# A change to a kernel

A Trainium2 kernel in Tile for eight cores. Each change is traced through the code before it is run; then its result is given, and at the end why.

## The inputs

From the reference program:

~~~python
D_MODEL = 1024
BATCH = 1
SEQ = 256
DEPTH = 1
CHUNK = 64
NORM_EPS = 1e-6
SSM_D_INNER = 2 * D_MODEL
SSM_HEAD_DIM = 64
SSM_HEADS = SSM_D_INNER // SSM_HEAD_DIM
SSM_GROUPS = 4
SSM_STATE = 128
SSM_CONV = 4
SSM_XBC = SSM_D_INNER + 2 * SSM_GROUPS * SSM_STATE
ATT_HEADS = 16
ATT_HEAD_DIM = 64
ATT_WIDTH = ATT_HEADS * ATT_HEAD_DIM
KV_LATENT = 256
IDX_HEADS = 8
IDX_HEAD_DIM = 64
TOPK_MAX = 256
Q_BLOCK = 128
MOE_GROUPS = 4
MOE_EXPERTS = 8
MOE_TOPK = 2
MOE_FF = 256
N_BRANCHES = 2
IN_SIZES = (SSM_D_INNER, SSM_XBC, SSM_HEADS, ATT_WIDTH, KV_LATENT,
            IDX_HEADS * IDX_HEAD_DIM, IDX_HEAD_DIM, IDX_HEADS, N_BRANCHES * D_MODEL)
IN_TOTAL = 9064
kernel_name = "hybrid_ssd_dsa_hmoe_block"
~~~

The reference program's inputs, by name, type and shape, before any split over the cores:

~~~text
x: bfloat16 [1, 256, 1024]
norm_mix_g: bfloat16 [1, 1024]
w_in: bfloat16 [1, 1024, 9064]
conv_w: bfloat16 [1, 4, 3072]
conv_b: bfloat16 [1, 3072]
dt_bias: bfloat16 [1, 32]
a_log: bfloat16 [1, 32]
d_skip: bfloat16 [1, 32]
ssm_norm_g: bfloat16 [1, 2048]
kv_norm_g: bfloat16 [1, 256]
w_uk: bfloat16 [1, 16, 256, 64]
w_uv: bfloat16 [1, 16, 256, 64]
gate_b: bfloat16 [1, 2, 1024]
w_branch_ssm: bfloat16 [1, 2048, 1024]
w_branch_att: bfloat16 [1, 1024, 1024]
w_out: bfloat16 [1, 1024, 1024]
norm_ffn_g: bfloat16 [1, 1024]
w_group: bfloat16 [1, 1024, 4]
b_group: bfloat16 [1, 4]
w_router: bfloat16 [1, 4, 1024, 8]
b_router: bfloat16 [1, 4, 8]
w_e1: bfloat16 [1, 4, 8, 1024, 256]
w_e3: bfloat16 [1, 4, 8, 1024, 256]
w_e2: bfloat16 [1, 4, 8, 256, 1024]
norm_final_g: bfloat16 [1024]
~~~

## The kernel

This version passes the check below. Parts that the changes do not touch are left out, as marked.

~~~python
import numpy as np
import concourse.bass as bass
from concourse import mybir
BF = mybir.dt.bfloat16
F32 = mybir.dt.float32
F16 = mybir.dt.float16
A = mybir.AluOpType
ACT = mybir.ActivationFunctionType
AX = mybir.AxisListType
EPS = 1e-6
CORES = ("core_a", "core_b", "hbm")
O_Z, O_XS, O_B, O_C, O_DT, O_Q = 0, 2048, 4096, 4608, 5120, 5152
O_CKV, O_QI, O_KI, O_WI, O_G0, O_G1 = 6176, 6432, 6944, 7008, 7016, 8040
def input_shard_spec():
    return {
        "w_branch_ssm": (None, None, CORES),
        "w_branch_att": (None, None, CORES),
        "w_out": (None, None, CORES),
        "w_uk": (None, CORES, None, None),
        "w_uv": (None, CORES, None, None),
        "a_log": (None, CORES),
        "d_skip": (None, CORES),
# ... lines 23 to 31 left out
def _tables():
    f = np.float32
    ident = np.eye(128, dtype=f)
    p = np.arange(128)
    sumhead = (p[:, None] % 32 == np.arange(32)[None, :]).astype(f)
    iota = np.broadcast_to(np.arange(64, dtype=f)[None, :], (128, 64))
    t1 = np.concatenate([ident, sumhead, iota, np.ones((128, 128), f)], 1)
    t2 = np.zeros((8, 128, 19), f)
    vis = np.zeros((8, 32, 256), f)
    own = np.zeros((8, 128, 32), np.float16)
    k = np.arange(256)
    for c in range(8):
        for hh in range(2):
# ... lines 45 to 53 left out
        for i in range(16):
            own[c, 16 * c + i, i] = 1
    sel = np.zeros((4, 4, 128), f)
    for h in range(4):
        sel[h, h] = 1
    h16 = np.float16
# ... lines 60 to 62 left out
    t0 = p[:, None]
    dist = np.concatenate([np.abs(t0 - np.arange(128)[None]), np.abs(t0 + 128 - k[None])], 1).astype(h16)
    rps = (p[:, None] % 16 == np.arange(32)[None, :]).astype(h16)
    t3 = np.concatenate([np.eye(128, dtype=h16), tri, maskx, dist, rps, np.ones((128, 128), h16)], 1)
    return t1, t2, vis, own, sel, t3
def kernel(tc, ins, outs):
    nc = tc.nc
    out = outs[0]
    t1, t2, vis_t, own_t, sel_t, t3 = _tables()
    d_t1 = nc.inline_tensor(t1, "c_t1")
    d_t2 = nc.inline_tensor(t2, "c_t2")
    d_vis = nc.inline_tensor(vis_t, "c_vis")
    d_own = nc.inline_tensor(own_t, "c_own")
    d_sel = nc.inline_tensor(sel_t, "c_sel")
    d_t3 = nc.inline_tensor(t3, "c_t3")
    with tc.sbuf_pool(name="sb", bufs=1) as sb, tc.psum_pool(name="ps", bufs=8) as pp:
        def T(shape, dt, name, tag=None):
            return sb.tile(shape, dt, name=name, tag=tag or name)
        def P(name="ps", shape=(128, 512), dt=F32):
            return pp.tile(list(shape), dt, name=name, tag="ps")
        pid = nc.sync.partition_id()
        pida = nc.scalar.partition_id()
# ... lines 85 to 87 left out
        wA = T([128, 8, 128], BF, "wA", "wA2")
        wB = T([128, 8, 68], BF, "wB")
        w_in = ins["w_in"][0]
        def win(dst, off, n, stride):
            nc.sync.dma_start(
                out=dst, in_=w_in[:, bass.ds(pid * stride + off, n)].rearrange("(k p) c -> p k c", p=128))
        nc.gpsimd.memset(wA[:, :, 64:96], 0.0)
        ident = T([128, 352], F32, "tab1")
        nc.scalar.dma_start(out=ident[:], in_=d_t1[:, :])
        win(wA[:, :, 0:64], O_QI, 64, 64)
        win(wA[:, :, 64:65], O_WI, 1, 1)
        win(wA[:, :, 96:112], O_CKV, 16, 16)
        win(wA[:, :, 112:128], O_CKV + 128, 16, 16)
        nc.sync.dma_start(out=wB[:, :, 0:64], in_=w_in[:, O_KI:O_KI + 64].rearrange("(k p) c -> p k c", p=128))
        win(wB[:, :, 64:68], O_DT, 4, 4)
        gm = T([128, 8], BF, "gm")
        nc.scalar.dma_start(out=gm[:], in_=ins["norm_mix_g"][0].rearrange("(k p) -> p k", p=128))
        tab2 = T([128, 19], F32, "tab2")
        nc.scalar.dma_start(out=tab2[:], in_=d_t2[bass.ds(pida, 1), :, :].rearrange("o p f -> (o p) f"))
        cwx = T([128, 2, 4], BF, "cwx")
        cwb = T([128, 2, 4], BF, "cwb")
        cbr = T([1, 512], BF, "cbr")
        gq = nc.scalar
        gidx = pida // 2
        conv_w, conv_b = ins["conv_w"][0], ins["conv_b"]
        for kk in range(4):
            gq.dma_start(out=cwx[:, :, kk], in_=conv_w[kk, bass.ds(pida * 256, 256)].rearrange("(p j) -> p j", j=2))
            for b in range(2):
                gq.dma_start(out=cwb[:, b, kk:kk + 1],
                             in_=conv_w[kk, bass.ds(gidx * 128 + 2048 + 512 * b, 128)].rearrange("(p o) -> p o", o=1))
        gq.dma_start(out=cbr[:, 0:256], in_=conv_b[:, bass.ds(pida * 256, 256)])
        for b in range(2):
            gq.dma_start(out=cbr[:, 256 + 128 * b:384 + 128 * b], in_=conv_b[:, bass.ds(gidx * 128 + 2048 + 512 * b, 128)])
        dtb = T([128, 2], BF, "dtb")
        gq.dma_start(out=dtb[64:68, 0:1], in_=ins["dt_bias"][0].rearrange("(p o) -> p o", o=1))
        gq.dma_start(out=dtb[64:68, 1:2], in_=ins["a_log"][0].rearrange("(p o) -> p o", o=1))
        sel = T([128, 4, 128], F32, "sel")
        gq.dma_start(out=sel[64:68, :, :], in_=d_sel[:, :, :])
        wBC = T([128, 8, 256], BF, "wBC", "wBC4")
        wXS = T([128, 8, 256], BF, "wXS", "wXS4")
        wZ = T([128, 8, 256], BF, "wZ")
        wQ = T([128, 8, 128], BF, "wQ", "wQ2")
        wG = T([128, 8, 256], BF, "wG")
# ... lines 131 to 134 left out
        vis = T([32, 256], F32, "vis")
        nc.sync.dma_start(out=vis[:], in_=d_vis[bass.ds(pid, 1), :, :].rearrange("o p f -> (o p) f"))
        tab3 = T([128, 1184], F16, "tab3")
        nc.sync.dma_start(out=tab3[:], in_=d_t3[:, :])
        wuk = T([128, 2, 2, 64], BF, "wuk")
        wuv = T([128, 2, 2, 64], BF, "wuv")
        for h in range(2):
            nc.sync.dma_start(out=wuk[:, :, h, :], in_=ins["w_uk"][0, h].rearrange("(j p) d -> p j d", p=128))
            nc.sync.dma_start(out=wuv[:, :, h, :], in_=ins["w_uv"][0, h].rearrange("(j p) d -> p j d", p=128))
        win(wQ[:], O_Q, 128, 128)
        win(wZ[:], O_Z, 256, 256)
        gkv = T([128, 2], BF, "gkv")
        gq.dma_start(out=gkv[:], in_=ins["kv_norm_g"][0].rearrange("(j p) -> p j", p=128))
        dsk = T([128, 1], BF, "dsk")
        for h in range(4):
            gq.dma_start(out=dsk[32 * h:32 * h + 32, 0:1], in_=ins["d_skip"][0:1, h:h + 1].broadcast_to([32, 1]))
        ngs = T([128, 2], BF, "ngs")
        gq.dma_start(out=ngs[:], in_=ins["ssm_norm_g"][0].rearrange("(p j) -> p j", j=2))
        gb = T([128, 2], BF, "gb")
        gq.dma_start(out=gb[:], in_=ins["gate_b"][0].rearrange("j p -> p j"))
        win(wG[:, :, 0:128], O_G0, 128, 128)
        win(wG[:, :, 128:256], O_G1, 128, 128)
        xo = T([128, 2, 128], BF, "xo")
        nc.sync.dma_start(out=xo[:], in_=ins["x"][0][:, bass.ds(pid * 128, 128)].rearrange("(j p) c -> p j c", p=128))
        wbs = T([128, 8, 256], BF, "wbs")
        nc.sync.dma_start(out=wbs[:], in_=ins["w_branch_ssm"][0].rearrange("(r p j) c -> p r (j c)", r=8, j=2))
        wba = T([128, 8, 128], BF, "wba")
        nc.sync.dma_start(out=wba[:], in_=ins["w_branch_att"][0].rearrange("(r p) c -> p r c", p=128))
        wo = T([128, 8, 128], BF, "wo")
        nc.sync.dma_start(out=wo[:], in_=ins["w_out"][0].rearrange("(r p) c -> p r c", p=128))
        wr = T([128, 36], BF, "wr")
        gq.dma_start(out=wr[:, 0:4], in_=ins["w_group"][0])
        gq.dma_start(out=wr[:, 4:36].rearrange("p (g e) -> p g e", g=4), in_=ins["w_router"][0].rearrange("g p e -> p g e"))
        gfo = T([128, 1], BF, "gfo")
        gq.dma_start(out=gfo[:], in_=ins["norm_ffn_g"][0, bass.ds(pida * 128, 128)].rearrange("(p o) -> p o", o=1))
        gff = T([128, 8], BF, "gff")
        gq.dma_start(out=gff[:], in_=ins["norm_ffn_g"][0].rearrange("(k p) -> p k", p=128))
        rb = T([128, 36], BF, "rb")
        gq.dma_start(out=rb[:, 0:4], in_=ins["b_group"][0:1, :].broadcast_to([128, 4]))
        gq.dma_start(out=rb[:, 4:36], in_=ins["b_router"][0:1].rearrange("o g e -> o (g e)").broadcast_to([128, 32]))
        own = T([128, 32], F16, "own")
        nc.sync.dma_start(out=own[:], in_=d_own[bass.ds(pid, 1), :, :].rearrange("o p f -> (o p) f"))
        gfin = T([64, 1024], BF, "gfin")
        nc.sync.dma_start(out=gfin[:], in_=ins["norm_final_g"].rearrange("(o f) -> o f", o=1).broadcast_to([64, 1024]))
        we = T([128, 4, 8, 512], BF, "we")
        w2 = T([128, 4, 2, 1024], BF, "w2")
        for e in range(4):
            nc.sync.dma_start(out=we[:, e, :, 0:256], in_=ins["w_e1"][0, 0, e].rearrange("(k p) f -> p k f", p=128))
            nc.sync.dma_start(out=we[:, e, :, 256:512], in_=ins["w_e3"][0, 0, e].rearrange("(k p) f -> p k f", p=128))
        for e in range(4):
            nc.sync.dma_start(out=w2[:, e], in_=ins["w_e2"][0, 0, e].rearrange("(k p) f -> p k f", p=128))
        identf = ident[:, 0:128]
        sumhead = ident[:, 128:160]
        iota = ident[:, 160:224]
        onesf = ident[:, 224:352]
        id16, tri, maskx = tab3[:, 0:128], tab3[:, 128:256], tab3[:, 256:640]
        dist, rps, ones16 = tab3[:, 640:1024], tab3[:, 1024:1056], tab3[:, 1056:1184]
        mh = T([128, 8], F32, "mh")
        nc.gpsimd.memset(mh[:], -0.5)
        e_c = T([128, 1], F32, "e_c")
# ... lines 195 to 199 left out
        yr = T([128, 8, 2, 256], F16, "yr")
        ar = T([128, 8, 256], F16, "ar")
        mr = T([128, 8, 256], F16, "mr")
        x1r = T([128, 8, 2, 128], F16, "x1r")
        lgr = T([128, 8, 80], F32, "lgr")
        por = T([128, 2, 1024], BF, "por")
        oall = T([128, 2, 1024], BF, "oall")
        with tc.collective(
# ... lines 208 to 210 left out
        ) as cc:
            S = list(cc.sems)
            def bc(sem, pairs, acquire, repeat=None, rearrange=None):
                inc = 0
                for dst, src in pairs:
                    kw = {"repeat": repeat} if repeat else {"rearrange": rearrange}
                    inc += cc.remote_dma_broadcast_einops(dst, src, remote_sem=sem, **kw)
                cc.wait_inc(sem, inc, acquire=[acquire])
# ... lines 219 to 228 left out
            nc.vector.tensor_scalar(hn[:, 0, :], xt[:, 0, :], rsx[:, 0:1], None, A.mult)
            nc.scalar.activation(hn[:, 1, :], xt[:, 1, :], ACT.Copy, scale=rsx[:, 1:2])
            gmf = T([128, 8], F32, "gmf")
            nc.gpsimd.tensor_copy(gmf[:], gm[:])
# ... lines 233 to 240 left out
            def proj(wtile, M, both, name):
                ps = P(name, (128, 256))
                n = 16 if both else 8
                i = 0
                for part in ([hi, lo] if both else [hi]):
                    for k in range(8):
                        nc.tensor.matmul(ps[0:M, :], lhsT=wtile(k), rhs=part[:, k, :], start=(i == 0), stop=(i == n - 1))
                        i += 1
                return ps
            psA = proj(lambda k: wA[:, k, :], 128, True, "psA")
            mA = T([128, 256], F32, "mA")
            nc.vector.tensor_copy(mA[0:65, :], psA[0:65, :])
# ... lines 253 to 256 left out
            psB = proj(lambda k: wB[:, k, :], 68, True, "psB")
# ... lines 258 to 304 left out
            cwf = T([128, 4, 4], F32, "cwf")
            nc.gpsimd.tensor_copy(cwf[:, 0:2, :], cwx[:])
            nc.gpsimd.tensor_copy(cwf[:, 2:4, :], cwb[:])
            dg = T([128, 4, 4, 128], BF, "dg")
            for c in range(4):
                for kk in range(4):
                    nc.gpsimd.tensor_scalar(dg[:, c, kk, :], identf, cwf[:, c, kk:kk + 1], None, A.mult)
            u = T([128, 4, 259], F16, "u")
            nc.gpsimd.memset(u[:, :, 0:3], 0.0)
            onesb = T([1, 256], BF, "onesb")
            nc.gpsimd.memset(onesb[:], 1.0)
            lhs = [lambda k: wXS[:, k, 0::2], lambda k: wXS[:, k, 1::2],
                   lambda k: wBC[:, k, 0:128], lambda k: wBC[:, k, 128:256]]
            bias = [cbr[:, 0:256:2], cbr[:, 1:256:2], cbr[:, 256:384], cbr[:, 384:512]]
            cv = T([128, 4, 256], F16, "cv")
            th = T([128, 6, 256], F16, "th")
            for c in (2, 3, 0, 1):
# ... lines 322 to 324 left out
                nc.tensor.matmul(pc[:], lhsT=bias[c], rhs=onesb[:], start=True, stop=False)
# ... lines 326 to 348 left out
            for s in range(2):
                for j in range(2):
                    nc.vector.tensor_tensor(
                        xd[:, s, j, :].rearrange("p (h q) -> p h q", h=4),
                        pxt[:, (s * 2 + j) * 128:(s * 2 + j + 1) * 128].rearrange("p (h q) -> p h q", h=4),
                        dct[:, 0, s, :].unsqueeze(2).broadcast_to([128, 4, 32]), A.mult)
            zy = T([128, 2, 2, 256], F32, "zy", "lo4")
            zs, yz = zy[:, 0], zy[:, 1]
            for j in range(2):
                ps = proj(lambda k: wZ[:, k, j::2], 128, False, "pz")
                nc.scalar.activation(th[:, 4 + j, :], ps[:], ACT.Tanh, scale=0.5)
                nc.vector.scalar_tensor_tensor(zs[:, j, :], th[:, 4 + j, :], 1.0, ps[:], A.add, A.mult)
            dskf = T([128, 3], F32, "dskf")
            nc.gpsimd.tensor_copy(dskf[:, 0:1], dsk[:])
            nc.gpsimd.tensor_copy(dskf[:, 1:3], ngs[:])
            yds = T([128, 2, 2, 256], F32, "yds", "xt4")
            yd, ysq = yds[:, 0], yds[:, 1]
            for j in range(2):
                py = P("py", (128, 256))
                for h in range(4):
                    nc.tensor.matmul(py[32 * h:32 * h + 32, :], lhsT=xd[:, 0, j, 32 * h:32 * h + 32], rhs=wd[:, h, 0:256],
                                     start=True, stop=False, tile_position=(0, 32 * h), skip_group_check=True)
                for h in range(4):
                    nc.tensor.matmul(py[32 * h:32 * h + 32, 128:256], lhsT=xd[:, 1, j, 32 * h:32 * h + 32],
                                     rhs=wd[:, h, 256:384], start=False, stop=True, tile_position=(0, 32 * h),
                                     skip_group_check=True)
                nc.vector.scalar_tensor_tensor(yd[:, j, :], cv[:, j, :], dskf[:, 0:1], py[:], A.mult, A.add)
# ... lines 376 to 392 left out
            nc.gpsimd.tensor_tensor(rsy[:], ssg[:], mh[:, 0:2], A.pow)
            def colbcast(rs, name):
                dgr = T([128, 2, 128], F32, name, "dgr")
                for t in range(2):
                    nc.vector.tensor_scalar(dgr[:, t, :], identf, rs[:, t:t + 1], None, A.mult)
                pb = P("pb", (128, 256))
                nc.tensor.matmul(pb[:], lhsT=onesf, rhs=dgr[:].rearrange("p t f -> p (t f)"), start=True, stop=True)
                return pb
            pb = colbcast(rsy, "dgy")
            y16 = T([128, 2, 256], F16, "y16")
            for j in range(2):
                nc.vector.scalar_tensor_tensor(y16[:, j, :], yz[:, j, :], dskf[:, 1 + j:2 + j], pb[:], A.mult, A.mult)
# ... lines 405 to 419 left out
            gkf = T([128, 2], F32, "gkf")
            nc.gpsimd.tensor_copy(gkf[:], gkv[:])
# ... lines 422 to 481 left out
            nc.gpsimd.tensor_scalar(gbf[:], gb[:], 0.5, None, A.mult)
# ... lines 483 to 494 left out
            gfof = T([128, 1], F32, "gfof")
            nc.gpsimd.tensor_copy(gfof[:], gfo[:])
            nc.gpsimd.tensor_scalar(wrf[:], wr[:], gfof[:, 0:1], None, A.mult)
            pbs = P("pbs", (128, 256))
            for r in range(8):
                for j in range(2):
                    nc.tensor.matmul(pbs[:], lhsT=wbs[:, r, j * 128:(j + 1) * 128], rhs=yr[:, r, j, :],
# ... lines 502 to 534 left out
            L = T([128, 2, 40], F32, "L")
# ... lines 536 to 616 left out
            gfff = T([128, 8], F32, "gfff")
            nc.gpsimd.tensor_copy(gfff[:], gff[:])
            idb = T([128, 128], BF, "idb")
            nc.gpsimd.tensor_copy(idb[:], identf)
            part = T([128, 2, 1024], BF, "part", "wXS4")
            def experts(rd):
# ... lines 623 to 649 left out
                GT = T([128, 2, 256], F16, "GT")
                hT = T([128, 2, 2, 128], BF, "hT")
                ob = T([128, 2, 1024], BF, "ob", "wBC4")
                for q in range(2):
                    ph = P("ph", (128, 512))
                    for k in range(8):
                        for e in range(2):
                            nc.tensor.matmul(ph[64 * e:64 * e + 64, :], lhsT=xs[:, k, (2 * q + e) * 64:(2 * q + e) * 64 + 64],
                                             rhs=we[:, 2 * q + e, k, :], start=(k == 0), stop=(k == 7),
                                             tile_position=(0, 64 * e), skip_group_check=True)
                    pgt = P("pgt", (128, 256), F16)
                    for j in range(2):
                        nc.tensor.transpose(pgt[:, j * 128:(j + 1) * 128],
                                            Sg[:, 4 * j + 2 * q:4 * j + 2 * q + 2, :].rearrange("p e s -> p (e s)"), id16)
                    nc.scalar.copy(GT[:, q, :], pgt[:])
                    tht = T([128, 256], F32, "tht%d" % q)
                    nc.scalar.activation(tht[:], ph[:, 0:256], ACT.Tanh, scale=0.5)
                    hs = T([128, 256], F32, "hs%d" % q)
                    nc.vector.scalar_tensor_tensor(hs[:], tht[:], 1.0, ph[:, 0:256], A.add, A.mult)
                    hid = T([128, 256], BF, "hid%d" % q)
                    nc.vector.tensor_tensor(hid[:], hs[:], ph[:, 256:512], A.mult)
# ... lines 671 to 685 left out
                for hf in range(2):
# ... lines 687 to 704 left out
            rpsb = T([128, 32], BF, "rpsb")
            nc.gpsimd.tensor_copy(rpsb[:], rps)
            pf = [P("pf", (64, 512)) for _ in range(2)]
            for hf in range(2):
                for j in range(2):
                    nc.tensor.matmul(pf[hf][32 * j:32 * j + 32, :], lhsT=own[:], rhs=x1r[:, 4 * hf:4 * hf + 4, j, :],
                                     start=True, stop=False, tile_position=(0, 32 * j), skip_group_check=True)
                for j in range(2):
                    nc.tensor.matmul(pf[hf][32 * j:32 * j + 32, :], lhsT=rpsb[:], rhs=por[:, j, hf * 512:(hf + 1) * 512],
                                     start=False, stop=True, tile_position=(0, 32 * j), skip_group_check=True)
            sf = T([64, 2], F32, "sf")
            for hf in range(2):
                nc.scalar.activation(junk[0:64, hf * 512:(hf + 1) * 512], pf[hf][:], ACT.Square, accum_out=sf[:, hf:hf + 1])
            sft = T([64, 1], F32, "sft")
            nc.vector.tensor_tensor(sft[:], sf[:, 0:1], sf[:, 1:2], A.add)
            nc.vector.tensor_scalar(sft[:], sft[:], 1.0 / 1024, EPS, A.mult, A.add)
            rsf = T([64, 1], F32, "rsf")
            nc.gpsimd.tensor_tensor(rsf[:], sft[:], mh[0:64, 0:1], A.pow)
            of = T([64, 1024], BF, "of")
            for hf in range(2):
                nc.vector.scalar_tensor_tensor(of[:, hf * 512:(hf + 1) * 512], pf[hf][:], rsf[:, 0:1],
                                               gfin[:, hf * 512:(hf + 1) * 512], A.mult, A.mult)
            bc(S[10], [(oall[:, 0, :], of[0:16, :]), (oall[:, 1, :], of[32:48, :])], oall[:], repeat="R p f -> S (R p) f")
            for j in range(2):
                nc.sync.dma_start(out=out[0, j * 128:(j + 1) * 128, :], in_=oall[:, j, :])
~~~

## The check

Each version is built for the chip and then run in the instruction-level simulator with its race detector on. The run must end, and the outputs must be finite and agree with the reference within bounds. A version can fail by a data race, a semaphore race, a deadlock, NaN or inf, wrong values, a read of memory that it has not written, or a refusal by the build. The simulator fills memory that was never written with NaN and refuses most reads of bytes that still belong to an earlier tile. Tile gives a tile its slot at its first write; tiles of one tag take their slots in the order in which the code first writes them, while other ready work may be reordered; a deadlock over slots is found when the kernel is built.

## Change 1, to the kernel above

~~~diff
--- before.py
+++ after.py
@@ -35,10 +35,10 @@
     p = np.arange(128)
     sumhead = (p[:, None] % 32 == np.arange(32)[None, :]).astype(f)
     iota = np.broadcast_to(np.arange(64, dtype=f)[None, :], (128, 64))
-    t1 = np.concatenate([ident, sumhead, iota, np.ones((128, 128), f)], 1)
+    t1 = np.concatenate([ident, sumhead, iota, np.ones((128, 128), f), (p[:, None] % 32 == p[None, :] % 32).astype(f)], 1)
     t2 = np.zeros((8, 128, 19), f)
     vis = np.zeros((8, 32, 256), f)
-    own = np.zeros((8, 128, 32), np.float16)
+    own = np.zeros((8, 128, 64), np.float16)
     k = np.arange(256)
     for c in range(8):
         for hh in range(2):
@@ -52,7 +52,7 @@
                 t = j * 128 + 16 * c + i
                 vis[c, j * 16 + i] = np.where(k < (t // 64 + 1) * 64, 0.0, -1e30)
         for i in range(16):
-            own[c, 16 * c + i, i] = 1
+            own[c, 16 * c + i, i] = own[c, 16 * c + i, 48 + i] = 1
     sel = np.zeros((4, 4, 128), f)
     for h in range(4):
         sel[h, h] = 1
@@ -62,7 +62,9 @@
     maskx = np.concatenate([mask, np.zeros((128, 128), h16), mask], 1)
     t0 = p[:, None]
     dist = np.concatenate([np.abs(t0 - np.arange(128)[None]), np.abs(t0 + 128 - k[None])], 1).astype(h16)
-    rps = (p[:, None] % 16 == np.arange(32)[None, :]).astype(h16)
+    r16 = (p[:, None] % 16 == np.arange(16)[None, :]).astype(h16)
+    z16 = np.zeros_like(r16)
+    rps = np.concatenate([r16, z16, z16, r16], 1)
     t3 = np.concatenate([np.eye(128, dtype=h16), tri, maskx, dist, rps, np.ones((128, 128), h16)], 1)
     return t1, t2, vis, own, sel, t3
 def kernel(tc, ins, outs):
@@ -92,7 +94,7 @@
             nc.sync.dma_start(
                 out=dst, in_=w_in[:, bass.ds(pid * stride + off, n)].rearrange("(k p) c -> p k c", p=128))
         nc.gpsimd.memset(wA[:, :, 64:96], 0.0)
-        ident = T([128, 352], F32, "tab1")
+        ident = T([128, 480], F32, "tab1")
         nc.scalar.dma_start(out=ident[:], in_=d_t1[:, :])
         win(wA[:, :, 0:64], O_QI, 64, 64)
         win(wA[:, :, 64:65], O_WI, 1, 1)
@@ -100,31 +102,29 @@
         win(wA[:, :, 112:128], O_CKV + 128, 16, 16)
         nc.sync.dma_start(out=wB[:, :, 0:64], in_=w_in[:, O_KI:O_KI + 64].rearrange("(k p) c -> p k c", p=128))
         win(wB[:, :, 64:68], O_DT, 4, 4)
-        gm = T([128, 8], BF, "gm")
-        nc.scalar.dma_start(out=gm[:], in_=ins["norm_mix_g"][0].rearrange("(k p) -> p k", p=128))
-        tab2 = T([128, 19], F32, "tab2")
-        nc.scalar.dma_start(out=tab2[:], in_=d_t2[bass.ds(pida, 1), :, :].rearrange("o p f -> (o p) f"))
-        cwx = T([128, 2, 4], BF, "cwx")
-        cwb = T([128, 2, 4], BF, "cwb")
-        cbr = T([1, 512], BF, "cbr")
-        gq = nc.scalar
-        gidx = pida // 2
-        conv_w, conv_b = ins["conv_w"][0], ins["conv_b"]
-        for kk in range(4):
-            gq.dma_start(out=cwx[:, :, kk], in_=conv_w[kk, bass.ds(pida * 256, 256)].rearrange("(p j) -> p j", j=2))
-            for b in range(2):
-                gq.dma_start(out=cwb[:, b, kk:kk + 1],
-                             in_=conv_w[kk, bass.ds(gidx * 128 + 2048 + 512 * b, 128)].rearrange("(p o) -> p o", o=1))
-        gq.dma_start(out=cbr[:, 0:256], in_=conv_b[:, bass.ds(pida * 256, 256)])
+        pidg = nc.gpsimd.partition_id()
+        prm = T([48, 128], BF, "prm")
+        nc.gpsimd.memset(prm[:], 0.0)
+        gq = nc.gpsimd
+        gidx = pidg // 2
+        conv_w, conv_b = ins["conv_w"][0], ins["conv_b"][0]
+        gq.dma_start(out=prm[0:8, :], in_=ins["norm_mix_g"][0].rearrange("(k p) -> k p", p=128))
         for b in range(2):
-            gq.dma_start(out=cbr[:, 256 + 128 * b:384 + 128 * b], in_=conv_b[:, bass.ds(gidx * 128 + 2048 + 512 * b, 128)])
+            gq.dma_start(out=prm[32 + 4 * b:36 + 4 * b, :], in_=conv_w[:, bass.ds(gidx * 128 + 2048 + 512 * b, 128)])
+            gq.dma_start(out=prm[42 + b:43 + b, :], in_=ins["conv_b"][:, bass.ds(gidx * 128 + 2048 + 512 * b, 128)])
+        for b in range(2):
+            gq.dma_start(out=prm[24 + 4 * b:28 + 4 * b, :], in_=conv_w[:, bass.ds(pidg * 256 + 128 * b, 128)])
+        gq.dma_start(out=prm[40:42, :], in_=conv_b[bass.ds(pidg * 256, 256)].rearrange("(j p) -> j p", j=2))
+        gq.dma_start(out=prm[8:16, :], in_=ins["norm_ffn_g"][0].rearrange("(k p) -> k p", p=128))
+        gq.dma_start(out=prm[16:18, :], in_=ins["kv_norm_g"][0].rearrange("(k p) -> k p", p=128))
+        gq.dma_start(out=prm[18:20, :], in_=ins["gate_b"][0])
+        gq.dma_start(out=prm[20:22, :], in_=ins["ssm_norm_g"][0].rearrange("(j p) -> j p", j=2))
+        gq.dma_start(out=prm[22:23, :], in_=ins["norm_ffn_g"][:, bass.ds(pidg * 128, 128)])
         dtb = T([128, 2], BF, "dtb")
         gq.dma_start(out=dtb[64:68, 0:1], in_=ins["dt_bias"][0].rearrange("(p o) -> p o", o=1))
         gq.dma_start(out=dtb[64:68, 1:2], in_=ins["a_log"][0].rearrange("(p o) -> p o", o=1))
-        sel = T([128, 4, 128], F32, "sel")
-        gq.dma_start(out=sel[64:68, :, :], in_=d_sel[:, :, :])
+        wXS = T([128, 8, 256], BF, "wXS", "wXS4")
         wBC = T([128, 8, 256], BF, "wBC", "wBC4")
-        wXS = T([128, 8, 256], BF, "wXS", "wXS4")
         wZ = T([128, 8, 256], BF, "wZ")
         wQ = T([128, 8, 128], BF, "wQ", "wQ2")
         wG = T([128, 8, 256], BF, "wG")
@@ -134,61 +134,67 @@
         win(wXS[:], O_XS, 256, 256)
         vis = T([32, 256], F32, "vis")
         nc.sync.dma_start(out=vis[:], in_=d_vis[bass.ds(pid, 1), :, :].rearrange("o p f -> (o p) f"))
-        tab3 = T([128, 1184], F16, "tab3")
+        sel = T([128, 4, 128], F32, "sel")
+        nc.sync.dma_start(out=sel[64:68, :, :], in_=d_sel[:, :, :])
+        tab2 = T([128, 19], F32, "tab2")
+        nc.sync.dma_start(out=tab2[:], in_=d_t2[bass.ds(pid, 1), :, :].rearrange("o p f -> (o p) f"))
+        tab3 = T([128, 1216], F16, "tab3")
         nc.sync.dma_start(out=tab3[:], in_=d_t3[:, :])
+        late = []
+        def ld(o, i):
+            late.append(nc.sync.dma_start(out=o, in_=i))
+        def lwin(dst, off, n):
+            ld(dst, w_in[:, bass.ds(pid * n + off, n)].rearrange("(k p) c -> p k c", p=128))
+        lwin(wZ[:], O_Z, 256)
         wuk = T([128, 2, 2, 64], BF, "wuk")
         wuv = T([128, 2, 2, 64], BF, "wuv")
+        lwin(wQ[:], O_Q, 128)
         for h in range(2):
-            nc.sync.dma_start(out=wuk[:, :, h, :], in_=ins["w_uk"][0, h].rearrange("(j p) d -> p j d", p=128))
-            nc.sync.dma_start(out=wuv[:, :, h, :], in_=ins["w_uv"][0, h].rearrange("(j p) d -> p j d", p=128))
-        win(wQ[:], O_Q, 128, 128)
-        win(wZ[:], O_Z, 256, 256)
-        gkv = T([128, 2], BF, "gkv")
-        gq.dma_start(out=gkv[:], in_=ins["kv_norm_g"][0].rearrange("(j p) -> p j", p=128))
-        dsk = T([128, 1], BF, "dsk")
-        for h in range(4):
-            gq.dma_start(out=dsk[32 * h:32 * h + 32, 0:1], in_=ins["d_skip"][0:1, h:h + 1].broadcast_to([32, 1]))
-        ngs = T([128, 2], BF, "ngs")
-        gq.dma_start(out=ngs[:], in_=ins["ssm_norm_g"][0].rearrange("(p j) -> p j", j=2))
-        gb = T([128, 2], BF, "gb")
-        gq.dma_start(out=gb[:], in_=ins["gate_b"][0].rearrange("j p -> p j"))
-        win(wG[:, :, 0:128], O_G0, 128, 128)
-        win(wG[:, :, 128:256], O_G1, 128, 128)
+            ld(wuk[:, :, h, :], ins["w_uk"][0, h].rearrange("(j p) d -> p j d", p=128))
+            ld(wuv[:, :, h, :], ins["w_uv"][0, h].rearrange("(j p) d -> p j d", p=128))
+        dsk = T([128, 2], BF, "dsk")
+        for h in range(2):
+            gq.dma_start(out=dsk[64 * h:64 * h + 64, :], in_=ins["d_skip"][0:1, h::2].broadcast_to([64, 2]))
+        lwin(wG[:, :, 0:128], O_G0, 128)
+        lwin(wG[:, :, 128:256], O_G1, 128)
+        wbs = T([128, 8, 2, 128], BF, "wbs")
+        ld(wbs[:], ins["w_branch_ssm"][0].rearrange("(r j p) c -> p r j c", r=8, j=2))
         xo = T([128, 2, 128], BF, "xo")
-        nc.sync.dma_start(out=xo[:], in_=ins["x"][0][:, bass.ds(pid * 128, 128)].rearrange("(j p) c -> p j c", p=128))
-        wbs = T([128, 8, 256], BF, "wbs")
-        nc.sync.dma_start(out=wbs[:], in_=ins["w_branch_ssm"][0].rearrange("(r p j) c -> p r (j c)", r=8, j=2))
+        ld(xo[:], ins["x"][0][:, bass.ds(pid * 128, 128)].rearrange("(j p) c -> p j c", p=128))
         wba = T([128, 8, 128], BF, "wba")
-        nc.sync.dma_start(out=wba[:], in_=ins["w_branch_att"][0].rearrange("(r p) c -> p r c", p=128))
+        ld(wba[:], ins["w_branch_att"][0].rearrange("(r p) c -> p r c", p=128))
         wo = T([128, 8, 128], BF, "wo")
-        nc.sync.dma_start(out=wo[:], in_=ins["w_out"][0].rearrange("(r p) c -> p r c", p=128))
+        ld(wo[:], ins["w_out"][0].rearrange("(r p) c -> p r c", p=128))
         wr = T([128, 36], BF, "wr")
         gq.dma_start(out=wr[:, 0:4], in_=ins["w_group"][0])
         gq.dma_start(out=wr[:, 4:36].rearrange("p (g e) -> p g e", g=4), in_=ins["w_router"][0].rearrange("g p e -> p g e"))
-        gfo = T([128, 1], BF, "gfo")
-        gq.dma_start(out=gfo[:], in_=ins["norm_ffn_g"][0, bass.ds(pida * 128, 128)].rearrange("(p o) -> p o", o=1))
-        gff = T([128, 8], BF, "gff")
-        gq.dma_start(out=gff[:], in_=ins["norm_ffn_g"][0].rearrange("(k p) -> p k", p=128))
         rb = T([128, 36], BF, "rb")
         gq.dma_start(out=rb[:, 0:4], in_=ins["b_group"][0:1, :].broadcast_to([128, 4]))
         gq.dma_start(out=rb[:, 4:36], in_=ins["b_router"][0:1].rearrange("o g e -> o (g e)").broadcast_to([128, 32]))
-        own = T([128, 32], F16, "own")
-        nc.sync.dma_start(out=own[:], in_=d_own[bass.ds(pid, 1), :, :].rearrange("o p f -> (o p) f"))
-        gfin = T([64, 1024], BF, "gfin")
-        nc.sync.dma_start(out=gfin[:], in_=ins["norm_final_g"].rearrange("(o f) -> o f", o=1).broadcast_to([64, 1024]))
+        own = T([128, 64], F16, "own")
+        gq.dma_start(out=own[:], in_=d_own[bass.ds(pidg, 1), :, :].rearrange("o p f -> (o p) f"))
+        gfin = T([128, 256], BF, "gfin")
+        for q in range(4):
+            gq.dma_start(out=gfin[32 * q:32 * q + 32, :],
+                         in_=ins["norm_final_g"][256 * q:256 * q + 256].rearrange("(o f) -> o f", o=1).broadcast_to([32, 256]))
         we = T([128, 4, 8, 512], BF, "we")
         w2 = T([128, 4, 2, 1024], BF, "w2")
+        nlate = len(late)
         for e in range(4):
-            nc.sync.dma_start(out=we[:, e, :, 0:256], in_=ins["w_e1"][0, 0, e].rearrange("(k p) f -> p k f", p=128))
-            nc.sync.dma_start(out=we[:, e, :, 256:512], in_=ins["w_e3"][0, 0, e].rearrange("(k p) f -> p k f", p=128))
+            ld(we[:, e, :, 0:256], ins["w_e1"][0, 0, e].rearrange("(k p) f -> p k f", p=128))
+            ld(we[:, e, :, 256:512], ins["w_e3"][0, 0, e].rearrange("(k p) f -> p k f", p=128))
         for e in range(4):
-            nc.sync.dma_start(out=w2[:, e], in_=ins["w_e2"][0, 0, e].rearrange("(k p) f -> p k f", p=128))
+            ld(w2[:, e], ins["w_e2"][0, 0, e].rearrange("(k p) f -> p k f", p=128))
+        SYNC = mybir.DependencyInfo(mybir.DependencyClass.Sync, mybir.DependencyReason.DATA)
+        for i in range(2, len(late)):
+            tc.add_manual_dep(late[i].ins, late[i - (2 if i < nlate else 1)].ins.name, SYNC, reason="bounded queue")
         identf = ident[:, 0:128]
         sumhead = ident[:, 128:160]
         iota = ident[:, 160:224]
         onesf = ident[:, 224:352]
+        qsum = ident[:, 352:480]
         id16, tri, maskx = tab3[:, 0:128], tab3[:, 128:256], tab3[:, 256:640]
-        dist, rps, ones16 = tab3[:, 640:1024], tab3[:, 1024:1056], tab3[:, 1056:1184]
+        dist, rps, ones16 = tab3[:, 640:1024], tab3[:, 1024:1088], tab3[:, 1088:1216]
         mh = T([128, 8], F32, "mh")
         nc.gpsimd.memset(mh[:], -0.5)
         e_c = T([128, 1], F32, "e_c")
@@ -203,7 +209,7 @@
         x1r = T([128, 8, 2, 128], F16, "x1r")
         lgr = T([128, 8, 80], F32, "lgr")
         por = T([128, 2, 1024], BF, "por")
-        oall = T([128, 2, 1024], BF, "oall")
+        oall = T([128, 8, 256], BF, "oall")
         with tc.collective(
             replica_groups=[list(range(8))],
             shared_outs=[b[:] for b in (qx, call, am, ssr, yr, ar, mr, x1r, lgr, por, oall)],
@@ -228,8 +234,15 @@
             hn = T([128, 2, 1024], F32, "hn", "hn8")
             nc.vector.tensor_scalar(hn[:, 0, :], xt[:, 0, :], rsx[:, 0:1], None, A.mult)
             nc.scalar.activation(hn[:, 1, :], xt[:, 1, :], ACT.Copy, scale=rsx[:, 1:2])
-            gmf = T([128, 8], F32, "gmf")
-            nc.gpsimd.tensor_copy(gmf[:], gm[:])
+            idb = T([128, 128], BF, "idb")
+            nc.vector.tensor_copy(idb[:], identf)
+            pprm = P("pprm", (128, 48), BF)
+            nc.tensor.transpose(pprm[:], prm[:], idb[0:48, 0:48])
+            pcol = T([128, 48], F32, "pcol")
+            nc.vector.tensor_copy(pcol[:], pprm[:])
+            gmf = pcol[:, 0:8]
+            cbm = T([128, 4], F32, "cbm")
+            nc.vector.tensor_copy(cbm[:], pcol[:, 40:44])
             hi = T([128, 8, 256], F16, "hi")
             lo = T([128, 8, 256], F16, "lo", "lo4")
             for k in range(8):
@@ -238,6 +251,14 @@
                     nc.tensor.transpose(pt[:, j * 128:(j + 1) * 128], hn[:, j, k * 128:(k + 1) * 128], identf)
                 nc.scalar.activation(hi[:, k, :], pt[:], ACT.Copy, scale=gmf[:, k:k + 1])
                 nc.vector.scalar_tensor_tensor(lo[:, k, :], pt[:], gmf[:, k:k + 1], hi[:, k, :], A.mult, A.subtract)
+            dg = T([128, 4, 5, 128], BF, "dg")
+            for (c0, eng) in ((2, nc.vector), (0, nc.gpsimd)):
+                o = 24 if c0 == 0 else 32
+                for jj in range(2):
+                    eng.tensor_tensor(dg[:, c0 + jj, 0:4, :], idb[:].unsqueeze(1).broadcast_to([128, 4, 128]),
+                                      pcol[:, o + 4 * jj:o + 4 * jj + 4].unsqueeze(2).broadcast_to([128, 4, 128]), A.mult)
+            nc.gpsimd.tensor_tensor(dg[:, :, 4, :], idb[:].unsqueeze(1).broadcast_to([128, 4, 128]),
+                                    cbm[:].unsqueeze(2).broadcast_to([128, 4, 128]), A.mult)
             def proj(wtile, M, both, name):
                 ps = P(name, (128, 256))
                 n = 16 if both else 8
@@ -247,14 +268,21 @@
                         nc.tensor.matmul(ps[0:M, :], lhsT=wtile(k), rhs=part[:, k, :], start=(i == 0), stop=(i == n - 1))
                         i += 1
                 return ps
-            psA = proj(lambda k: wA[:, k, :], 128, True, "psA")
+            psA = P("psA", (128, 256))
+            psB = P("psB", (128, 256))
+            for k in range(8):
+                for i, part in enumerate((hi, lo)):
+                    st, sp = (k == 0 and i == 0), (k == 7 and i == 1)
+                    nc.tensor.matmul(psA[:], lhsT=wA[:, k, :], rhs=part[:, k, :], start=st, stop=sp)
+                    nc.tensor.matmul(psB[0:68, :], lhsT=wB[:, k, :], rhs=part[:, k, :], start=st, stop=sp)
             mA = T([128, 256], F32, "mA")
-            nc.vector.tensor_copy(mA[0:65, :], psA[0:65, :])
+            evA = nc.vector.tensor_copy(mA[0:65, :], psA[0:65, :])
+            for i in range(2):
+                tc.add_manual_dep(late[i].ins, evA.ins.name, SYNC, reason="index exchange first")
             c16 = T([128, 256], F16, "c16")
             nc.scalar.copy(c16[96:128, :], psA[96:128, :])
             bc(S[0], [(qx[:], mA[0:65, :].rearrange("p (j t) -> p j t", j=2))], qx[:], rearrange="R p j (S i) -> S p R j i")
             bc(S[1], [(call[:, 0, :], c16[96:112, :]), (call[:, 1, :], c16[112:128, :])], call[:], repeat="R p f -> S (R p) f")
-            psB = proj(lambda k: wB[:, k, :], 68, True, "psB")
             kT = T([128, 256], F32, "kT")
             nc.scalar.copy(kT[0:64, :], psB[0:64, :])
             dtbf = T([128, 2], F32, "dtbf")
@@ -302,27 +330,19 @@
             mk = T([32, 256], BF, "mk")
             nc.vector.tensor_scalar(mk[:], sc[:], -1e38, 1e30, A.is_gt, A.mult)
             bc(S[2], [(am[:, 0, :], mk[0:16, :]), (am[:, 1, :], mk[16:32, :])], am[:], repeat="R p f -> S (R p) f")
-            cwf = T([128, 4, 4], F32, "cwf")
-            nc.gpsimd.tensor_copy(cwf[:, 0:2, :], cwx[:])
-            nc.gpsimd.tensor_copy(cwf[:, 2:4, :], cwb[:])
-            dg = T([128, 4, 4, 128], BF, "dg")
-            for c in range(4):
-                for kk in range(4):
-                    nc.gpsimd.tensor_scalar(dg[:, c, kk, :], identf, cwf[:, c, kk:kk + 1], None, A.mult)
             u = T([128, 4, 259], F16, "u")
             nc.gpsimd.memset(u[:, :, 0:3], 0.0)
-            onesb = T([1, 256], BF, "onesb")
+            onesb = T([128, 256], BF, "onesb")
             nc.gpsimd.memset(onesb[:], 1.0)
-            lhs = [lambda k: wXS[:, k, 0::2], lambda k: wXS[:, k, 1::2],
+            lhs = [lambda k: wXS[:, k, 0:128], lambda k: wXS[:, k, 128:256],
                    lambda k: wBC[:, k, 0:128], lambda k: wBC[:, k, 128:256]]
-            bias = [cbr[:, 0:256:2], cbr[:, 1:256:2], cbr[:, 256:384], cbr[:, 384:512]]
             cv = T([128, 4, 256], F16, "cv")
             th = T([128, 6, 256], F16, "th")
             for c in (2, 3, 0, 1):
                 ps = proj(lhs[c], 128, False, "pxb")
                 nc.scalar.copy(u[:, c, 3:259], ps[:])
                 pc = P("pc", (128, 256))
-                nc.tensor.matmul(pc[:], lhsT=bias[c], rhs=onesb[:], start=True, stop=False)
+                nc.tensor.matmul(pc[:], lhsT=dg[:, c, 4, :], rhs=onesb[:], start=True, stop=False)
                 for kk in range(4):
                     nc.tensor.matmul(pc[:], lhsT=dg[:, c, kk, :], rhs=u[:, c, kk:kk + 256], start=False, stop=(kk == 3))
                 nc.scalar.activation(th[:, c, :], pc[:], ACT.Tanh, scale=0.5)
@@ -347,32 +367,30 @@
                     nc.tensor.transpose(pxt[:, (s * 2 + j) * 128:(s * 2 + j + 1) * 128], cv[:, j, s * 128:(s + 1) * 128], id16)
             xd = T([128, 2, 2, 128], F16, "xd")
             for s in range(2):
-                for j in range(2):
-                    nc.vector.tensor_tensor(
-                        xd[:, s, j, :].rearrange("p (h q) -> p h q", h=4),
-                        pxt[:, (s * 2 + j) * 128:(s * 2 + j + 1) * 128].rearrange("p (h q) -> p h q", h=4),
-                        dct[:, 0, s, :].unsqueeze(2).broadcast_to([128, 4, 32]), A.mult)
+                nc.vector.tensor_tensor(
+                    xd[:, s].rearrange("p j (h q) -> p (j h) q", h=2),
+                    pxt[:, s * 256:(s + 1) * 256].rearrange("p (h q) -> p h q", h=4),
+                    dct[:, 0, s, :].unsqueeze(2).broadcast_to([128, 4, 64]), A.mult)
             zy = T([128, 2, 2, 256], F32, "zy", "lo4")
             zs, yz = zy[:, 0], zy[:, 1]
             for j in range(2):
-                ps = proj(lambda k: wZ[:, k, j::2], 128, False, "pz")
+                ps = proj(lambda k: wZ[:, k, j * 128:(j + 1) * 128], 128, False, "pz")
                 nc.scalar.activation(th[:, 4 + j, :], ps[:], ACT.Tanh, scale=0.5)
                 nc.vector.scalar_tensor_tensor(zs[:, j, :], th[:, 4 + j, :], 1.0, ps[:], A.add, A.mult)
-            dskf = T([128, 3], F32, "dskf")
-            nc.gpsimd.tensor_copy(dskf[:, 0:1], dsk[:])
-            nc.gpsimd.tensor_copy(dskf[:, 1:3], ngs[:])
+            dskf = T([128, 2], F32, "dskf")
+            nc.gpsimd.tensor_copy(dskf[:], dsk[:])
             yds = T([128, 2, 2, 256], F32, "yds", "xt4")
             yd, ysq = yds[:, 0], yds[:, 1]
             for j in range(2):
                 py = P("py", (128, 256))
-                for h in range(4):
-                    nc.tensor.matmul(py[32 * h:32 * h + 32, :], lhsT=xd[:, 0, j, 32 * h:32 * h + 32], rhs=wd[:, h, 0:256],
-                                     start=True, stop=False, tile_position=(0, 32 * h), skip_group_check=True)
-                for h in range(4):
-                    nc.tensor.matmul(py[32 * h:32 * h + 32, 128:256], lhsT=xd[:, 1, j, 32 * h:32 * h + 32],
-                                     rhs=wd[:, h, 256:384], start=False, stop=True, tile_position=(0, 32 * h),
+                for h in range(2):
+                    nc.tensor.matmul(py[64 * h:64 * h + 64, :], lhsT=xd[:, 0, j, 64 * h:64 * h + 64], rhs=wd[:, 2 * j + h, 0:256],
+                                     start=True, stop=False, tile_position=(0, 64 * h), skip_group_check=True)
+                for h in range(2):
+                    nc.tensor.matmul(py[64 * h:64 * h + 64, 128:256], lhsT=xd[:, 1, j, 64 * h:64 * h + 64],
+                                     rhs=wd[:, 2 * j + h, 256:384], start=False, stop=True, tile_position=(0, 64 * h),
                                      skip_group_check=True)
-                nc.vector.scalar_tensor_tensor(yd[:, j, :], cv[:, j, :], dskf[:, 0:1], py[:], A.mult, A.add)
+                nc.vector.scalar_tensor_tensor(yd[:, j, :], cv[:, j, :], dskf[:, j:j + 1], py[:], A.mult, A.add)
                 nc.vector.tensor_tensor(yz[:, j, :], yd[:, j, :], zs[:, j, :], A.mult)
                 nc.scalar.activation(ysq[:, j, :], yz[:, j, :], ACT.Square)
             pss = P("pss", (128, 2))
@@ -401,7 +419,7 @@
             pb = colbcast(rsy, "dgy")
             y16 = T([128, 2, 256], F16, "y16")
             for j in range(2):
-                nc.vector.scalar_tensor_tensor(y16[:, j, :], yz[:, j, :], dskf[:, 1 + j:2 + j], pb[:], A.mult, A.mult)
+                nc.vector.scalar_tensor_tensor(y16[:, j, :], yz[:, j, :], pcol[:, 20 + j:21 + j], pb[:], A.mult, A.mult)
             bc(S[4], [(yr[:], y16[:])], yr[:], repeat="R p j f -> S p R j f")
             ps = proj(lambda k: wQ[:, k, :], 128, False, "pq")
             qT = T([128, 256], F16, "qT")
@@ -417,8 +435,7 @@
             rsc = T([128, 2], F32, "rsc")
             nc.vector.tensor_scalar(msc[:], pcs[:], 1.0 / 256, EPS, A.mult, A.add)
             nc.gpsimd.tensor_tensor(rsc[:], msc[:], mh[:, 0:2], A.pow)
-            gkf = T([128, 2], F32, "gkf")
-            nc.gpsimd.tensor_copy(gkf[:], gkv[:])
+            gkf = pcol[:, 16:18]
             pb = colbcast(rsc, "dgc")
             cn = T([128, 2, 256], F16, "cn")
             for j in range(2):
@@ -479,7 +496,7 @@
             nc.scalar.copy(a16[:], pav[:])
             bc(S[5], [(ar[:], a16[:])], ar[:], repeat="R p f -> S p R f")
             gbf = T([128, 2], F32, "gbf")
-            nc.gpsimd.tensor_scalar(gbf[:], gb[:], 0.5, None, A.mult)
+            nc.gpsimd.tensor_scalar(gbf[:], pcol[:, 18:20], 0.5, None, A.mult)
             tg = T([128, 2, 256], F32, "tg", "csq2")
             for j in range(2):
                 ps = proj(lambda k: wG[:, k, j * 128:(j + 1) * 128], 128, False, "pg")
@@ -492,13 +509,11 @@
             xoT = T([128, 256], F32, "xoT")
             nc.scalar.copy(xoT[:], pxo[:])
             wrf = T([128, 36], F32, "wrf")
-            gfof = T([128, 1], F32, "gfof")
-            nc.gpsimd.tensor_copy(gfof[:], gfo[:])
-            nc.gpsimd.tensor_scalar(wrf[:], wr[:], gfof[:, 0:1], None, A.mult)
+            nc.gpsimd.tensor_scalar(wrf[:], wr[:], pcol[:, 22:23], None, A.mult)
             pbs = P("pbs", (128, 256))
             for r in range(8):
                 for j in range(2):
-                    nc.tensor.matmul(pbs[:], lhsT=wbs[:, r, j * 128:(j + 1) * 128], rhs=yr[:, r, j, :],
+                    nc.tensor.matmul(pbs[:], lhsT=wbs[:, r, j, :], rhs=yr[:, r, j, :],
                                      start=(r == 0 and j == 0), stop=(r == 7 and j == 1))
             m0 = T([128, 256], F32, "m0")
             nc.vector.scalar_tensor_tensor(m0[:], tg[:, 0, :], 1.0, pbs[:], A.add, A.mult)
@@ -614,10 +629,7 @@
             nc.vector.tensor_reduce(cmx[:], pcnt[:], AX.X, A.max)
             cmi = T([128, 1], mybir.dt.int32, "cmi")
             nc.vector.tensor_copy(cmi[:], cmx[:])
-            gfff = T([128, 8], F32, "gfff")
-            nc.gpsimd.tensor_copy(gfff[:], gff[:])
-            idb = T([128, 128], BF, "idb")
-            nc.gpsimd.tensor_copy(idb[:], identf)
+            gfff = pcol[:, 8:16]
             part = T([128, 2, 1024], BF, "part", "wXS4")
             def experts(rd):
                 if rd:
@@ -650,24 +662,20 @@
                 GT = T([128, 2, 256], F16, "GT")
                 hT = T([128, 2, 2, 128], BF, "hT")
                 ob = T([128, 2, 1024], BF, "ob", "wBC4")
+                ph = [P("ph", (128, 512)) for _ in range(2)]
                 for q in range(2):
-                    ph = P("ph", (128, 512))
                     for k in range(8):
                         for e in range(2):
-                            nc.tensor.matmul(ph[64 * e:64 * e + 64, :], lhsT=xs[:, k, (2 * q + e) * 64:(2 * q + e) * 64 + 64],
+                            nc.tensor.matmul(ph[q][64 * e:64 * e + 64, :], lhsT=xs[:, k, (2 * q + e) * 64:(2 * q + e) * 64 + 64],
                                              rhs=we[:, 2 * q + e, k, :], start=(k == 0), stop=(k == 7),
                                              tile_position=(0, 64 * e), skip_group_check=True)
-                    pgt = P("pgt", (128, 256), F16)
-                    for j in range(2):
-                        nc.tensor.transpose(pgt[:, j * 128:(j + 1) * 128],
-                                            Sg[:, 4 * j + 2 * q:4 * j + 2 * q + 2, :].rearrange("p e s -> p (e s)"), id16)
-                    nc.scalar.copy(GT[:, q, :], pgt[:])
+                for q in range(2):
                     tht = T([128, 256], F32, "tht%d" % q)
-                    nc.scalar.activation(tht[:], ph[:, 0:256], ACT.Tanh, scale=0.5)
+                    nc.scalar.activation(tht[:], ph[q][:, 0:256], ACT.Tanh, scale=0.5)
                     hs = T([128, 256], F32, "hs%d" % q)
-                    nc.vector.scalar_tensor_tensor(hs[:], tht[:], 1.0, ph[:, 0:256], A.add, A.mult)
+                    nc.vector.scalar_tensor_tensor(hs[:], tht[:], 1.0, ph[q][:, 0:256], A.add, A.mult)
                     hid = T([128, 256], BF, "hid%d" % q)
-                    nc.vector.tensor_tensor(hid[:], hs[:], ph[:, 256:512], A.mult)
+                    nc.vector.tensor_tensor(hid[:], hs[:], ph[q][:, 256:512], A.mult)
                     pht = P("pht", (128, 256), BF)
                     for j in range(2):
                         nc.tensor.transpose(pht[:, j * 128:(j + 1) * 128], hid[:, j * 128:(j + 1) * 128], idb[:])
@@ -683,6 +691,12 @@
                             nc.vector.tensor_copy(ob[:, q, 0:512], pe2[:])
                         else:
                             nc.scalar.copy(ob[:, q, 512:1024], pe2[:])
+                for q in range(2):
+                    pgt = P("pgt", (128, 256), F16)
+                    for j in range(2):
+                        nc.tensor.transpose(pgt[:, j * 128:(j + 1) * 128],
+                                            Sg[:, 4 * j + 2 * q:4 * j + 2 * q + 2, :].rearrange("p e s -> p (e s)"), id16)
+                    nc.scalar.copy(GT[:, q, :], pgt[:])
                 for hf in range(2):
                     for j in range(2):
                         pm = P("pm", (128, 512))
@@ -702,28 +716,31 @@
                 for rd in range(1, 4):
                     experts(rd)
             bc(S[9], [(por[:], part[:])], por[:], rearrange="R (S i) j f -> S (R i) j f")
-            rpsb = T([128, 32], BF, "rpsb")
+            rpsb = T([128, 64], BF, "rpsb")
             nc.gpsimd.tensor_copy(rpsb[:], rps)
-            pf = [P("pf", (64, 512)) for _ in range(2)]
-            for hf in range(2):
-                for j in range(2):
-                    nc.tensor.matmul(pf[hf][32 * j:32 * j + 32, :], lhsT=own[:], rhs=x1r[:, 4 * hf:4 * hf + 4, j, :],
-                                     start=True, stop=False, tile_position=(0, 32 * j), skip_group_check=True)
-                for j in range(2):
-                    nc.tensor.matmul(pf[hf][32 * j:32 * j + 32, :], lhsT=rpsb[:], rhs=por[:, j, hf * 512:(hf + 1) * 512],
-                                     start=False, stop=True, tile_position=(0, 32 * j), skip_group_check=True)
-            sf = T([64, 2], F32, "sf")
-            for hf in range(2):
-                nc.scalar.activation(junk[0:64, hf * 512:(hf + 1) * 512], pf[hf][:], ACT.Square, accum_out=sf[:, hf:hf + 1])
-            sft = T([64, 1], F32, "sft")
-            nc.vector.tensor_tensor(sft[:], sf[:, 0:1], sf[:, 1:2], A.add)
-            nc.vector.tensor_scalar(sft[:], sft[:], 1.0 / 1024, EPS, A.mult, A.add)
-            rsf = T([64, 1], F32, "rsf")
-            nc.gpsimd.tensor_tensor(rsf[:], sft[:], mh[0:64, 0:1], A.pow)
-            of = T([64, 1024], BF, "of")
-            for hf in range(2):
-                nc.vector.scalar_tensor_tensor(of[:, hf * 512:(hf + 1) * 512], pf[hf][:], rsf[:, 0:1],
-                                               gfin[:, hf * 512:(hf + 1) * 512], A.mult, A.mult)
-            bc(S[10], [(oall[:, 0, :], of[0:16, :]), (oall[:, 1, :], of[32:48, :])], oall[:], repeat="R p f -> S (R p) f")
-            for j in range(2):
-                nc.sync.dma_start(out=out[0, j * 128:(j + 1) * 128, :], in_=oall[:, j, :])
+            pf = P("pf", (128, 256))
+            for j in range(2):
+                for q in range(4):
+                    nc.tensor.matmul(pf[32 * q:32 * q + 32, :], lhsT=own[:, 32 * j:32 * j + 32], rhs=x1r[:, 2 * q:2 * q + 2, j, :],
+                                     start=(j == 0), stop=False, tile_position=(0, 32 * q), skip_group_check=True)
+            for j in range(2):
+                for q in range(4):
+                    nc.tensor.matmul(pf[32 * q:32 * q + 32, :], lhsT=rpsb[:, 32 * j:32 * j + 32],
+                                     rhs=por[:, j, q * 256:(q + 1) * 256], start=False, stop=(j == 1),
+                                     tile_position=(0, 32 * q), skip_group_check=True)
+            sf = T([128, 1], F32, "sf")
+            nc.scalar.activation(junk[:, 0:256], pf[:], ACT.Square, accum_out=sf[:])
+            pq = P("psf", (128, 1))
+            nc.tensor.matmul(pq[:], lhsT=qsum, rhs=sf[:], start=True, stop=True)
+            sft = T([128, 1], F32, "sft")
+            nc.vector.tensor_scalar(sft[:], pq[:], 1.0 / 1024, EPS, A.mult, A.add)
+            rsf = T([128, 1], F32, "rsf")
+            nc.gpsimd.tensor_tensor(rsf[:], sft[:], mh[:, 0:1], A.pow)
+            of = T([128, 256], BF, "of")
+            nc.vector.scalar_tensor_tensor(of[:], pf[:], rsf[:, 0:1], gfin[:], A.mult, A.mult)
+            bc(S[10], [(oall[:], of[:])], oall[:], repeat="R p f -> S p R f")
+            for q in range(4):
+                for j in range(2):
+                    eng = nc.sync if j == 0 else nc.scalar
+                    eng.dma_start(out=out[0, j * 128:(j + 1) * 128, q * 256:(q + 1) * 256].rearrange("(r i) f -> i r f", r=8),
+                                  in_=oall[32 * q + 16 * j:32 * q + 16 * j + 16, :, :])
~~~

### Trace

1. The diff, in order.
   - `t1` gains 128 columns, `own` goes to 64 columns and `rps` to 64. `tab1` is 480 wide and `tab3` 1216.
   - About ten small parameter tiles become rows of `prm` [48,128] on the gpsimd queue.
   - `sel` and `tab2` move to sync. Later sync loads are listed in `late` and chained by manual deps.
   - `wXS`, `wZ`, `wbs`, `d_skip` and `ssm_norm_g` change from `2p+j` to `128j+p` channels.
   - `own` and `gfin` move to gpsimd; `gfin` and `oall` are reshaped.
   - `idb`, `pprm`, `pcol`, `cbm` and `dg` are built early; `psA` and `psB` are interleaved.
   - The conv bias becomes a diagonal matmul. `xd` and `py` use 64-wide heads.
   - `experts` holds two `ph` banks and transposes `GT` later.
   - The tail uses one `pf` [128,256], `qsum`, a new S[10] pattern and eight output DMAs.

2. Table widths. `t1` is 128+32+64+128+128 = 480, so `qsum = ident[:, 352:480]` is in bounds. `t3` is 128+128+384+384+64+128 = 1216, so `rps` at 1024:1088 and `ones16` at 1088:1216 fit. Closed.

3. Does every `prm` row have a writer before the transpose? The memset covers all 48 rows.
   - DMAs then write 0:8, 8:16, 16:18, 18:20, 20:22, 22, 24:32, 32:40, 40:42, 42 and 43. Rows 23 and 44:47 stay zero.
   - Tile records the memset-to-DMA and DMA-to-transpose dependencies through the tile accesses.
   - The transpose takes bf16 [48,128] with `idb[0:48, 0:48]` into bf16 [128,48]. The count is even at unit step, so by the Trainium skill's PSUM page each pair fills its aligned word. VectorE may read bf16 from PSUM.

4. Do the `pcol` columns match their consumers?
   - `gmf` is 0:8, `gfff` 8:16, `gkf` 16:18, gate bias 18:20, norm gain 20+j, FFN gain 22.
   - Conv weights: for c=0, `o=24` gives 24:28; c=1 gives 28:32; c=2 gives 32:36; c=3 gives 36:40. The loads put x channels at `24+4b` and B, C at `32+4b`. Bias 40:44 is x0, x1, B, C.
   - The GpSimd multiplications read only SBUF, never `pprm`. Each index agrees.

5. Is the conv bias right? `lhsT=dg[:, c, 4, :]` is diag(bias) over 128 rows and `onesb` is now [128,256] ones, so out[m,n] = bias[m]. That matmul has `start=True` over the whole output, and four taps follow with `start=False`. All 128 rows of `onesb` are memset.

6. Is the channel change carried everywhere? Channel = 256·core + 128j + p, so head = 2j + p//64.
   - `xd[:, s]` viewed as `(j h) q` has step 64 and four heads, matched with `dct[:, 0, s, :]`; `pxt` for s=1 is columns 256:512, blocks (1,0) and (1,1).
   - `py` uses `wd[:, 2 * j + h]`: j=0 takes heads 0,1, and j=1 takes 2,3.
   - `dsk[64h.., j]` comes from `d_skip[0:1, h::2]`, element h+2j. `wZ` uses `j * 128`.
   - `ssm_norm_g` uses `(j p)` and `w_branch_ssm` uses `(r j p)`, read as `wbs[:, r, j, :]` against `yr[:, r, j, :]`.
   - The group sum at lines 376 to 392 is partly left out; its `pss` is [128,2], two columns that `rsy` applies per token half. A sum over all local channels does not depend on their order. Nothing printed keeps the old interleave.

7. `py` accumulation: the first matmul of head h starts quadrants 2h and 2h+1 over 256 columns, and the second adds to 128:256 of the same quadrants. The skill's zero region is bank × quadrants written, so h=1 does not clear h=0. Closed.

8. Can the manual deps make a cycle?
   - `late` has 12 entries before the experts: wZ, wQ, four wuk/wuv, two wG, wbs, xo, wba, wo. Then 8 for `we` and 4 for `w2`, 24 in all.
   - late[2] follows late[0], late[11] follows late[9], late[12] follows late[11], and late[23] follows late[22]. late[0] and late[1] follow `evA`.
   - `evA` needs psA: `wA`, `hi`, `lo`, hence `pcol`, `prm` and the x load. The printed ones are not in `late`.
   - Could the sync queue sit blocked at late[0] ahead of a load that `evA` needs? Scheduling follows dependencies, so late[0] is placed after `evA` and its ancestors, including an x load in left-out lines. No cycle is visible. The edge does point from work traced before `tc.collective` to work inside it, and no printed line shows how that entry is scheduled.

9. PSUM slots: psA and psB are two live banks of eight, accumulating interleaved. Each has its own bank, so one `first_mm` cannot clear the other's bits. In `experts`, ph[0] and ph[1] are both written first and freed by q's `hs` and `hid`; `pht` and `pe2` then take others, and `pgt` comes later. Their consumers need no later bank. `Sg` merely lives longer, and no printed tile between shares its tag. `GT` is written before `pm`, its printed successor stage. Closed, with lines 623 to 649 and 671 to 685 partly unseen.

10. Does `pf` add the right rows? `own[:, 0:32]` is nonzero only in columns 0:16, and `own[:, 32:64]` only in 48:64, local 16:31.
    - q=0, j=0 starts quadrant 0 with x1r cores 0:2, 2×128 = 256 columns. q=3 uses cores 6:8 at partitions 96:128.
    - j=1 has `start=False`; bits are set, so it adds zeros to rows 0:16 and values to 16:32.
    - `rpsb` has the same column pattern, and `por[:, j, q*256...]` gives the same 256 features. All agree.

11. Row sums: `qsum[p,m]` is 1 when p%32 = m%32, so each row gets the four q sums, 1024 features, and is divided by 1024. `gfin[32q..]` holds `norm_final_g[256q:256q+256]`. `pf` is read by ScalarE and later by VectorE, ordered through `sf`. `junk[:, 0:256]` needs 128 partitions; its declaration is left out.

12. Exchange and store: `R p f -> S p R f` places core R's [128,256] into `oall[:, R, :]`, the form already used for `ar`. Store: partition 32q+16j+i, core r goes to token 128j+16r+i, columns q·256. The last, q=3 j=1, reads partitions 112:128. The eight stores cover all 256×1024 outputs once.

13. Space: `dg` grows 1024 bytes and `tab1` 512, while `gfin` and `of` each shrink by 1536 and `cbr` goes. Net growth is negative.

14. Forecast: no fault is found on the printed lines. The riskiest new access is the late[0] wait on `evA`, closed by the dependency-ordered scheduling in step 8. The remaining doubt is the collective entry and the unseen size of `junk`. The version is expected to pass; a hang is the next likeliest.

Verdict before the run: it passes the check (chance of passing: 77 in 100).

### Result

The version passed the check.

## Why change 1 passed

A near version read memory that it had not written, or went out of bounds:

~~~text
concourse.bass_interp.WorkerFailure: Worker process crashed during simulation: 2 (exit code 1), 3 (exit code 1), 4 (exit code 1), 5 (exit code 1), 6 (exit code 1), 7 (exit code 1), 8 (exit code 1)
Worker 2 raised ValueError: prm_120: access pattern [[256, 4], [1, 256]] at element offset 3072, with 2-byte elements, spans bytes [0, 512) of each partition, counted from the tensor's first byte there, but the tensor's bytes there are [0, 256). On trn2 a run past the end does not wrap into the next partition: it lands on whatever is allocated after the tensor in the same one. Keep the access inside the tensor, or allocate one tensor that covers the whole range
[cut]
~~~

From that version to this one:

~~~diff
--- before.py
+++ after.py
@@ -113,5 +113,6 @@
             gq.dma_start(out=prm[32 + 4 * b:36 + 4 * b, :], in_=conv_w[:, bass.ds(gidx * 128 + 2048 + 512 * b, 128)])
             gq.dma_start(out=prm[42 + b:43 + b, :], in_=ins["conv_b"][:, bass.ds(gidx * 128 + 2048 + 512 * b, 128)])
-        gq.dma_start(out=prm[24:32, :].rearrange("(k j) p -> k j p", j=2), in_=conv_w[:, bass.ds(pidg * 256, 256)].rearrange("k (j p) -> k j p", j=2))
+        for b in range(2):
+            gq.dma_start(out=prm[24 + 4 * b:28 + 4 * b, :], in_=conv_w[:, bass.ds(pidg * 256 + 128 * b, 128)])
         gq.dma_start(out=prm[40:42, :], in_=conv_b[bass.ds(pidg * 256, 256)].rearrange("(j p) -> j p", j=2))
         gq.dma_start(out=prm[8:16, :], in_=ins["norm_ffn_g"][0].rearrange("(k p) -> k p", p=128))
@@ -256,5 +257,5 @@
                 for jj in range(2):
                     eng.tensor_tensor(dg[:, c0 + jj, 0:4, :], idb[:].unsqueeze(1).broadcast_to([128, 4, 128]),
-                                      (pcol[:, o + jj:o + 8:2] if c0 == 0 else pcol[:, o + 4 * jj:o + 4 * jj + 4]).unsqueeze(2).broadcast_to([128, 4, 128]), A.mult)
+                                      pcol[:, o + 4 * jj:o + 4 * jj + 4].unsqueeze(2).broadcast_to([128, 4, 128]), A.mult)
             nc.gpsimd.tensor_tensor(dg[:, :, 4, :], idb[:].unsqueeze(1).broadcast_to([128, 4, 128]),
                                     cbm[:].unsqueeze(2).broadcast_to([128, 4, 128]), A.mult)
~~~

The place most open to failure is the load of eight x-channel tap rows into `prm`. A partition of `prm` holds 128 bf16 values, 256 bytes.

The near version wrote `prm[24:32, :].rearrange("(k j) p -> k j p", j=2)`. The message prints the resulting pattern: `[[256, 4], [1, 256]]` at offset 3072, which is 24 × 128. So dim 0 steps two partitions, and `j` and `p` merge into one run of 256 elements, 512 bytes, past the 256 there.

The message gives the deciding rule: a run past the end stays in the same partition. The DMA page gives what lies behind it, that a DMA takes the partition from dim 0 only, and says such an access builds and runs but mis-addresses; the simulator refused it. On a chip it was not run.

Here two loads replace it: `prm[24 + 4 * b:28 + 4 * b, :]`, four whole rows each, b=0 at 24:28 and b=1 at 28:32, from `pidg * 256 + 128 * b`. The row order becomes `4*j + k`, and the reader changed with it: `pcol[:, o + 4 * jj:o + 4 * jj + 4]`, with `o` 24 for x. Load and reader agree, so the taps are right.

The trace in hindsight. The forecast was right. Step 4 decided the index side: it matched 24:28 and 28:32 to `24+4b`. Step 3 listed "24:32" as written but never tested whether each destination steps partitions in dim 0 only, the point where the near version broke.

Two slips: step 3's "Rows 23 and 44:47 stay zero" omits row 47 in slice notation; the rows that no DMA writes are 23 and 44:48. Step 10's "local 16:31" has the same fault: columns 48:64 of `own` are local 16:32, as that step's later "16:32" has it.

Step 8 rested on left-out lines for the x load and on an assumed scheduling order, step 9 on unseen parts of `experts`, step 11 on the unseen `junk`. The pass settles for the simulator its doubts about the `evA` edge into the collective and about the size of `junk`.

To carry over. When small parameters are packed as rows of one SBUF tile, check that every DMA destination steps partitions in its first dim only and stays within one row, and that the reader's column order matches the load's row order.
